# A change to a kernel

A Trainium2 kernel in Tile. Each change is traced through the code before it is run; then its result is given, and at the end why.

## The inputs

From the reference program:

~~~python
D_MODEL = 1024
BATCH = 1
SEQ = 512
DEPTH = 1
MIX_WIDTH = 256
CONV_K = 3
GMLP_GROUPS = 4
GMLP_CHUNK = 128
HEAD_DIM = 64
SB_HEADS = MIX_WIDTH // HEAD_DIM
FOX_HEADS = MIX_WIDTH // HEAD_DIM
Q_BLOCK = 128
N_BRANCH = 4
FFN_HIDDEN = -(-8 * D_MODEL // (3 * 256)) * 256
EPS = 1e-6
IN_SPLIT_SIZES = (MIX_WIDTH, MIX_WIDTH, MIX_WIDTH, 2 * MIX_WIDTH, MIX_WIDTH, MIX_WIDTH, MIX_WIDTH,
                  MIX_WIDTH, MIX_WIDTH, MIX_WIDTH, FOX_HEADS, N_BRANCH * D_MODEL)
N_IN = sum(IN_SPLIT_SIZES)
kernel_name = 'hybrid_gated_conv_gmlp_stickbreak_fox'
_drawn_inputs = setup_inputs
def setup_inputs(seed: int = 0) -> dict:
    key = jax.random.key(seed)
    ks = jax.random.split(key, 16)
    f32 = jnp.float32
    nrm = lambda k, shape: jax.random.normal(k, shape, f32)
    return {
        'x': nrm(ks[0], (BATCH, SEQ, D_MODEL)),
        'norm_mix_g': 1.0 + 0.05 * nrm(ks[1], (DEPTH, D_MODEL)),
        'w_in': nrm(ks[2], (DEPTH, D_MODEL, N_IN)) * D_MODEL ** -0.5,
        'w_conv': nrm(ks[3], (DEPTH, CONV_K, MIX_WIDTH)) * CONV_K ** -0.5,
        'w_spatial': nrm(ks[4], (DEPTH, GMLP_GROUPS, GMLP_CHUNK, GMLP_CHUNK)) * GMLP_CHUNK ** -0.5,
        'b_spatial': 1.0 + 0.1 * nrm(ks[5], (DEPTH, GMLP_GROUPS, GMLP_CHUNK)),
        'gmlp_ln_g': 1.0 + 0.05 * nrm(ks[6], (DEPTH, MIX_WIDTH)),
        'gmlp_ln_b': 0.02 * nrm(ks[7], (DEPTH, MIX_WIDTH)),
        'fox_q_norm_g': 1.0 + 0.05 * nrm(ks[8], (DEPTH, HEAD_DIM)),
        'fox_k_norm_g': 1.0 + 0.05 * nrm(ks[9], (DEPTH, HEAD_DIM)),
        'fox_forget_b': 2.0 + 0.5 * nrm(ks[10], (DEPTH, FOX_HEADS)),
        'w_branch': nrm(ks[11], (DEPTH, N_BRANCH, MIX_WIDTH, D_MODEL)) * MIX_WIDTH ** -0.5,
        'w_out': nrm(ks[12], (DEPTH, D_MODEL, D_MODEL)) * D_MODEL ** -0.5,
        'norm_ffn_g': 1.0 + 0.05 * nrm(ks[13], (DEPTH, D_MODEL)),
        'w_ffn_in': nrm(ks[14], (DEPTH, D_MODEL, 2 * FFN_HIDDEN)) * D_MODEL ** -0.5,
        'w_ffn_out': nrm(ks[15], (DEPTH, FFN_HIDDEN, D_MODEL)) * FFN_HIDDEN ** -0.5,
    }
def setup_inputs(seed=0):
    import zlib
    import numpy as np
    out = dict(_drawn_inputs(seed))
    spreads = {}
    factors = {'gmlp_ln_g': 5.007,
     'gmlp_ln_b': 8.0,
     'fox_q_norm_g': 8.0,
     'fox_k_norm_g': 7.116,
     'b_spatial': 2.746,
     'norm_ffn_g': 2.722}
    for name, (base, spread) in spreads.items():
        noise = np.random.default_rng([zlib.crc32(name.encode()), seed]).standard_normal(out[name].shape)
        drawn = base * np.exp(spread * noise) if base else spread * noise
        out[name] = __import__('jax').numpy.asarray(drawn.astype(out[name].dtype))
    for name, factor in factors.items():
        out[name] = (out[name] * factor).astype(out[name].dtype)
    return out
~~~

## The kernel

This version passes the check below.

~~~python
from contextlib import ExitStack
import numpy as np
import concourse.bass as bass
import concourse.tile as tile
from concourse import bacc, mybir
from concourse import bass_utils
from concourse.masks import make_identity
from concourse._compat import with_exitstack
F32 = mybir.dt.float32
F32R = mybir.dt.float32r
BF16 = mybir.dt.bfloat16
AF = mybir.ActivationFunctionType
ALU = mybir.AluOpType
AX = mybir.AxisListType
P = 128
T = 512
D = 1024
KT = D // P
NT = T // P
MIX = 256
HD = 64
HEADS = 4
NB = 4
FFN = 2816
FK = FFN // P
FH = FK // 2
EPS = 1e-6
NEG = -1e30
UNITS = 8
WARM = 11
JO = [0, 512, 896, 1152]
JN = 1280
OFF = dict(cb=0, cc=256, cx=512, u=768, gv=1024, sbq=1280, sbk=1536, sbv=1792,
           fxq=2048, fxk=2304, fxv=2560, f=2816, gate=2820)
C_G1, C_G2, C_CONV, C_GQ, C_GK, C_BF = 0, 8, 16, 22, 23, 24
C_LNG, C_LNB, C_BS = 28, 284, 540
N_SMALL = 796
MIXED = (("cc", 0), ("cx", 0), ("fxq", 0), ("cb", 0), ("fxk", 0), ("cc", 1), ("fxq", 1), ("cx", 1), ("fxk", 1), ("cb", 1))
def unit_stream():
    s = []
    def block(m, col, ks):
        for k in ks:
            s.append((m, k, col))
    for k in range(KT):
        for nm in ("sbq", "sbk"):
            for b in range(2):
                s.append(("w_in", k, OFF[nm] + b * P))
    for nm, b in (("u", 0), ("u", 1)) + MIXED:
        block("w_in", OFF[nm] + b * P, range(KT))
    for n in range(NB):
        for d in range(KT):
            block("w_in", OFF["gate"] + n * D + d * P, range(KT))
            block(f"w_branch{n}", d * P, range(2))
    for d in range(KT):
        block("w_out", d * P, range(KT))
    for half in range(2):
        ks = range(half * FH, (half + 1) * FH)
        for j in ks:
            block("w_ffn_in", j * P, range(KT))
            block("w_ffn_in", FFN + j * P, range(KT))
        for d in range(KT):
            block("w_ffn_out", d * P, ks)
    return s
STREAM = unit_stream()
NCHUNK = -(-len(STREAM) // UNITS)
@with_exitstack
def mixer_kernel(ctx, tc, xT, units, wt1, wt2, wsT, small, out):
    nc = tc.nc
    V, S, G, PE = nc.vector, nc.scalar, nc.gpsimd, nc.tensor
    const = ctx.enter_context(tc.tile_pool(name="const", bufs=1))
    wpool = ctx.enter_context(tc.tile_pool(name="wpool", bufs=3))
    slots = ctx.enter_context(tc.tile_pool(name="slots", bufs=1))
    sm = ctx.enter_context(tc.tile_pool(name="sm", bufs=4))
    psum = ctx.enter_context(tc.tile_pool(name="psum", bufs=1, space=bass.MemoryType.PSUM))
    BUFS = dict(xg=16, y=18, att=4, aug=6, mrg=8, tmp=6, gt=4)
    uid = [0]
    def nm(p):
        uid[0] += 1
        return f"{p}_{uid[0]}"
    def slot(tag, dtype=F32):
        return slots.tile([P, T], dtype, tag=tag, bufs=BUFS[tag], name=nm(tag))
    def big(dtype=F32):
        return slots.tile([P, JN + NT * HEADS], dtype, tag="big", bufs=4, name=nm("big"))
    def js(j):
        return slice(JO[j], JO[j] + T - j * P)
    def bank(tag="g"):
        return psum.tile([P, T], F32, tag=tag, bufs=dict(g=3, a=5)[tag], name=nm("ps"))
    def f(t):
        return t.bitcast(F32)
    def split(dst_hi, dst_lo, src):
        S.activation(dst_hi, src, AF.Copy)
        V.tensor_tensor(dst_lo, src, f(dst_hi), op=ALU.subtract)
    def mm3(ps, a, b, start, stop, b_late=False):
        (ah, al), (bh, bl) = a, b
        if b_late:
            PE.matmul(out=ps, lhsT=ah, rhs=bh, start=start, stop=False)
            PE.matmul(out=ps, lhsT=al, rhs=bh, start=False, stop=False)
            PE.matmul(out=ps, lhsT=ah, rhs=bl, start=False, stop=stop)
            return
        PE.matmul(out=ps, lhsT=ah, rhs=bh, start=start, stop=False)
        PE.matmul(out=ps, lhsT=ah, rhs=bl, start=False, stop=False)
        PE.matmul(out=ps, lhsT=al, rhs=bh, start=False, stop=stop)
    chunks = {}
    def load_units(c, part, parts):
        if part == 0:
            chunks[c] = (wpool.tile([P, UNITS * P], F32, tag="raw", bufs=3, name=nm("raw")),
                         wpool.tile([P, UNITS * P], F32R, tag="whi", name=nm("whi")),
                         wpool.tile([P, UNITS * P], F32R, tag="wlo", bufs=2, name=nm("wlo")))
        n = UNITS * P // parts
        raw, hi, lo = (t[:, part * n:(part + 1) * n] for t in chunks[c])
        nc.sync.dma_start(out=raw, in_=units[c, :, part * n:(part + 1) * n])
        split(hi, lo, raw)
    pos = [0]
    def next_unit(expect):
        u = pos[0]
        assert STREAM[u] == expect, (STREAM[u], expect)
        pos[0] += 1
        c, j = divmod(u, UNITS)
        parts = 2 if c < KT // 2 else 1
        if j % (UNITS // parts) == 0:
            load_units(c, j * parts // UNITS, parts)
        _, hi, lo = chunks[c]
        return hi[:, j * P:(j + 1) * P], lo[:, j * P:(j + 1) * P]
    warm = slot("tmp", BF16)
    V.memset(warm, 0.0)
    one = const.tile([P, 1], F32, name="one")
    V.memset(one, 1.0)
    S.activation(one, one, AF.Copy)
    warm_ps = bank("g")
    for _ in range(WARM):
        PE.matmul(out=warm_ps, lhsT=warm[:, 0:P], rhs=warm, start=True, stop=True)
    sml = const.tile([P, N_SMALL], F32, name="sml")
    nc.sync.dma_start(out=sml[:, 0:C_LNG], in_=small[:, 0:C_LNG])
    xs, xh, xl = [], [], []
    def load_x(k):
        x_k = slot("y")
        nc.sync.dma_start(out=x_k, in_=xT[k * P:(k + 1) * P, :])
        xs.append(x_k)
    ssum = slot("mrg")
    def x_parts(k):
        x_k, g = xs[k], sml[:, C_G1 + k:C_G1 + k + 1]
        hi, lo = slot("xg", F32R), slot("xg", F32R)
        if k:
            S.activation(hi, x_k, AF.Copy, scale=g)
        else:
            V.tensor_scalar(hi, x_k, g, None, op0=ALU.mult)
        V.scalar_tensor_tensor(lo, x_k, g, f(hi), op0=ALU.mult, op1=ALU.subtract)
        xh.append(hi)
        xl.append(lo)
    def x_square(k):
        sq = slot("tmp") if k else ssum
        S.activation(sq, xs[k], AF.Square)
        if k:
            V.tensor_tensor(ssum, ssum, sq, op=ALU.add)
    ident = const.tile([P, P], F32, name="ident")
    make_identity(nc, ident)
    ident_b = const.tile([P, P], BF16, name="ident_b")
    V.tensor_copy(ident_b, ident)
    meanm = const.tile([P, 1], F32, name="meanm")
    V.memset(meanm, 1.0 / D)
    ones_f = const.tile([P, P], F32, name="ones_f")
    V.memset(ones_f, 1.0)
    tri = const.tile([P, P], F32, name="tri")
    G.affine_select(out=tri, in_=ones_f, compare_op=ALU.is_ge, fill=0.0, base=0,
                    pattern=[[1, P]], channel_multiplier=-1)
    ntri = const.tile([P, P], F32, name="ntri")
    negs = const.tile([P, P], F32, name="negs")
    V.memset(negs, -1.0)
    G.affine_select(out=ntri, in_=negs, compare_op=ALU.is_ge, fill=0.0, base=0,
                    pattern=[[-1, P]], channel_multiplier=1)
    ntri_r = const.tile([P, P], F32R, name="ntri_r")
    V.tensor_copy(ntri_r, ntri)
    negs_r = const.tile([P, P], F32R, name="negs_r")
    V.tensor_copy(negs_r, negs)
    zero = slot("tmp")[:, 0:P]
    V.memset(zero, 0.0)
    msk = slot("tmp")[:, 0:P]
    mask_sb = const.tile([P, P], BF16, name="mask_sb")
    G.affine_select(out=msk, in_=zero, compare_op=ALU.is_gt, fill=NEG, base=0,
                    pattern=[[1, P]], channel_multiplier=-1)
    V.tensor_copy(mask_sb, msk)
    msk2 = slot("tmp")[:, 0:P]
    mask_fx = const.tile([P, P], BF16, name="mask_fx")
    G.affine_select(out=msk2, in_=zero, compare_op=ALU.is_ge, fill=NEG, base=0,
                    pattern=[[-1, P]], channel_multiplier=1)
    V.tensor_copy(mask_fx, msk2)
    hm = slot("tmp")[:, 0:P]
    V.memset(hm, 0.0)
    V.memset(hm[0:HD, 0:HD], 1.0 / HD)
    V.memset(hm[HD:P, HD:P], 1.0 / HD)
    hm_r = const.tile([P, P], F32R, name="hm_r")
    V.tensor_copy(hm_r, hm)
    eps = const.tile([P, 1], F32, name="eps")
    V.memset(eps, EPS)
    def rms(ssum, name):
        ps = bank("a")
        for i in range(NT):
            PE.matmul(out=ps[:, i:i + 1], lhsT=ssum[:, i * P:(i + 1) * P], rhs=meanm, start=(i == 0),
                      stop=(i == NT - 1), skip_group_check=True)
        rc = const.tile([P, NT], F32, name=nm("rc"))
        S.activation(rc, ps[:, 0:NT], AF.Sqrt, bias=eps)
        V.reciprocal(rc, rc)
        ps = bank("a")
        for i in range(NT):
            PE.matmul(out=ps[:, i * P:(i + 1) * P], lhsT=rc[:, i:i + 1].broadcast_to([P, P]), rhs=ident,
                      start=(i == 0), stop=(i == NT - 1), skip_group_check=True)
        r = const.tile([P, T], F32, tag="rms", name=name)
        S.activation(r, ps, AF.Copy)
        return rc, r
    def proj_block(col, tag="g"):
        ps = bank(tag)
        for k in range(KT):
            mm3(ps, next_unit(("w_in", k, col)), (xh[k], xl[k]), k == 0, k == KT - 1)
        return ps
    ps_qk = {(n, b): bank("a") for n in ("sbq", "sbk") for b in range(2)}
    load_x(0)
    for k in range(KT):
        x_parts(k)
        for n in ("sbq", "sbk"):
            for b in range(2):
                unit = next_unit(("w_in", k, OFF[n] + b * P))
                mm3(ps_qk[n, b], unit, (xh[k], xl[k]), k == 0, k == KT - 1)
                if len(xs) == k + 1 < KT:
                    load_x(k + 1)
        x_square(k)
    nc.sync.dma_start(out=sml[:, C_LNG:], in_=small[:, C_LNG:])
    rc, r1 = rms(ssum, "r1")
    sb = {}
    for n in ("sbq", "sbk"):
        for b in range(2):
            sb[n, b] = slot("y")
            V.scalar_tensor_tensor(sb[n, b], ps_qk[n, b], HD ** -0.5 if n == "sbq" else 1.0, r1, op0=ALU.mult, op1=ALU.mult)
    y = {}
    for n in (1, 0, 2, 3):
        for b in range(2):
            y[n, b] = tuple(slot("att" if n == 2 else "y", F32R) for _ in range(2))
    u = []
    for b in range(2):
        t = slot("mrg")
        V.tensor_tensor(t, proj_block(OFF["u"] + b * P), r1, op=ALU.mult)
        S.activation(t, t, AF.Gelu_apprx_tanh)
        u.append(t)
    def token_group(wt, width, nk, banks):
        for c in range(KT // nk):
            raw = wpool.tile([P, nk * width], F32, tag="raw", bufs=3, name=nm("raw"))
            nc.sync.dma_start(out=raw, in_=wt[c])
            hi = wpool.tile([P, nk * width], F32R, tag="whi", name=nm("whi"))
            lo = wpool.tile([P, nk * width], F32R, tag="wlo", bufs=2, name=nm("wlo"))
            split(hi, lo, raw)
            for kk in range(nk):
                k = c * nk + kk
                ws = slice(kk * width, (kk + 1) * width)
                for i in range(NT):
                    ts = slice(i * P, (i + 1) * P)
                    mm3(banks[i][:, :width], (xh[k][:, ts], xl[k][:, ts]), (hi[:, ws], lo[:, ws]),
                        k == 0, k == KT - 1, True)
    def v_parts(banks, cs, name):
        hi = slots.tile([P, NT, MIX], F32R, tag="v", bufs=4, name=nm(name))
        lo = slots.tile([P, NT, MIX], F32R, tag="v", bufs=4, name=nm(name))
        for i in range(NT):
            r = rc[:, i:i + 1]
            S.activation(hi[:, i], banks[i][:, cs], AF.Copy, scale=r)
            V.scalar_tensor_tensor(lo[:, i], banks[i][:, cs], r, f(hi[:, i]), op0=ALU.mult, op1=ALU.subtract)
        v3 = const.tile([P, MIX], F32, name=nm(name))
        S.activation(v3, banks[3][:, cs], AF.Copy, scale=rc[:, 3:4])
        return hi, lo, v3
    t1 = [bank("a") for _ in range(NT)]
    token_group(wt1, 512, 2, t1)
    sbv = v_parts(t1, slice(256, 512), "sbv")
    vh = slots.tile([P, NT, MIX], F32R, tag="v", bufs=4, name="vh")
    vl = slots.tile([P, NT, MIX], F32R, tag="v", bufs=4, name="vl")
    gvs = []
    var = sm.tile([P, NT], F32, tag="var", bufs=1, name=nm("var"))
    for i in range(NT):
        if i % 2 == 0:
            pair = slot("tmp")
        gv = pair[:, (i % 2) * MIX:(i % 2 + 1) * MIX]
        mu = sm.tile([P, 1], F32, tag="mu", name=nm("mu"))
        S.activation(gv, t1[i][:, 0:MIX], AF.Gelu_apprx_tanh, scale=rc[:, i:i + 1], accum_out=mu)
        V.tensor_scalar_mul(mu, mu, 1.0 / MIX)
        V.tensor_scalar(gv, gv, mu, None, op0=ALU.subtract)
        sq = slot("tmp")
        S.activation(sq[:, 0:MIX], gv, AF.Square, accum_out=var[:, i:i + 1])
        gvs.append(gv)
    S.activation(var, var, AF.Sqrt, scale=1.0 / MIX, bias=eps)
    V.reciprocal(var, var)
    for i, gv in enumerate(gvs):
        V.scalar_tensor_tensor(gv, gv, var[:, i:i + 1], sml[:, C_LNG:C_LNG + MIX], op0=ALU.mult, op1=ALU.mult)
        V.tensor_tensor(gv, gv, sml[:, C_LNB:C_LNB + MIX], op=ALU.add)
        split(vh[:, i], vl[:, i], gv)
    wsr = slot("tmp").rearrange("p (g t) -> p g t", g=4)
    nc.scalar.dma_start(out=wsr, in_=wsT)
    wsm = slot("tmp").rearrange("p (g t) -> p g t", g=4)
    G.affine_select(out=wsm, in_=wsr, compare_op=ALU.is_ge, fill=0.0, base=0,
                    pattern=[[0, 4], [1, P]], channel_multiplier=-1)
    wsh = big(F32R)[:, 0:T].rearrange("p (g t) -> p g t", g=4)
    wsl = big(F32R)[:, 0:T].rearrange("p (g t) -> p g t", g=4)
    split(wsh, wsl, wsm)
    gq = const.tile([P, 1], F32, name="gq")
    V.tensor_scalar_mul(gq, sml[:, C_GQ:C_GQ + 1], HD ** -0.5)
    fx = {}
    def fox_block(n, b):
        t = slot("y")
        V.tensor_tensor(t, proj_block(OFF[n] + b * P), r1, op=ALU.mult)
        fx[n, b] = t
        sq = slot("tmp")
        S.activation(sq, t, AF.Square)
        sqh, sql = slot("tmp", F32R), slot("tmp", F32R)
        split(sqh, sql, sq)
        return n, t, sq, sqh, sql
    def fox_norm(n, t, sq, sqh, sql):
        ps = bank("g")
        PE.matmul(out=ps, lhsT=hm_r, rhs=sqh, start=True, stop=False)
        PE.matmul(out=ps, lhsT=hm_r, rhs=sql, start=False, stop=True)
        S.activation(sq, ps, AF.Sqrt, bias=eps)
        V.reciprocal(sq, sq)
        g = gq if n == "fxq" else sml[:, C_GK:C_GK + 1]
        V.scalar_tensor_tensor(t, t, g, sq, op0=ALU.mult, op1=ALU.mult)
    cv = {}
    def conv_block(n, b):
        ps = proj_block(OFF[n] + b * P)
        if n == "cc":
            cv[b] = slot("gt")
            V.tensor_tensor(cv[b], ps, r1, op=ALU.mult)
        elif n == "cx":
            cx, acc = slot("gt"), slot("gt")
            V.tensor_tensor(cx, ps, r1, op=ALU.mult)
            V.tensor_tensor(cx, cv[b], cx, op=ALU.mult)
            w = [sml[:, C_CONV + 3 * b + i:C_CONV + 3 * b + i + 1] for i in range(3)]
            V.tensor_scalar(acc, cx, w[2], None, op0=ALU.mult)
            V.scalar_tensor_tensor(acc[:, 1:], cx[:, :T - 1], w[1], acc[:, 1:], op0=ALU.mult, op1=ALU.add)
            V.scalar_tensor_tensor(acc[:, 2:], cx[:, :T - 2], w[0], acc[:, 2:], op0=ALU.mult, op1=ALU.add)
            V.tensor_tensor(acc, acc, r1, op=ALU.mult)
            cv[b] = acc
        else:
            V.tensor_tensor(cv[b], ps, cv[b], op=ALU.mult)
            split(*y[0, b], cv[b])
    def mixed(blocks):
        norm = None
        for n, b in blocks:
            if n in ("fxq", "fxk"):
                norm = fox_block(n, b)
            else:
                conv_block(n, b)
                if norm:
                    fox_norm(*norm)
                norm = None
    mixed(MIXED[:2])
    for b in range(2):
        for c2 in range(2):
            ps = bank("a")
            for c in range(2):
                ch = 2 * c2 + c
                cs = slice(b * P, (b + 1) * P)
                dst = ps[:, c * 256:(c + 1) * 256]
                wv = (wsh[:, 2 * b:2 * b + 2, :], wsl[:, 2 * b:2 * b + 2, :])
                (ah, al), (bh, bl) = (vh[:, ch, cs], vl[:, ch, cs]), wv
                PE.matmul(out=dst, lhsT=ah, rhs=bh, start=(c == 0), stop=False, skip_group_check=True)
                PE.matmul(out=dst, lhsT=ah, rhs=bl, start=False, stop=False, skip_group_check=True)
                PE.matmul(out=dst, lhsT=al, rhs=bh, start=False, stop=(c == 1), skip_group_check=True)
            for e in range(2):
                rows = slice(e * HD, (e + 1) * HD)
                src = ps.rearrange("p (c g t) -> p c g t", c=2, g=2)[rows, :, e, :]
                t = sm.tile([P, 2, P], F32, tag="mx", bufs=1, name=nm("mx"))
                bs = sml[rows, C_BS + b * P:C_BS + (b + 1) * P].unsqueeze(1).broadcast_to([HD, 2, P])
                uu = u[b].rearrange("p (c t) -> p c t", t=P)[rows, 2 * c2:2 * c2 + 2, :]
                V.tensor_tensor(t[rows], src, bs, op=ALU.add)
                V.tensor_tensor(uu, t[rows], uu, op=ALU.mult)
    for b in range(2):
        split(*y[1, b], u[b])
    t2 = [bank("a") for _ in range(NT)]
    token_group(wt2, 260, 4, t2)
    fxv = v_parts(t2, slice(0, 256), "fxv")
    fr = sm.tile([P, NT, HEADS], F32, tag="fr", bufs=1, name="fr")
    for i in range(NT):
        V.scalar_tensor_tensor(fr[:, i], t2[i][:, 256:260], rc[:, i:i + 1], sml[:, C_BF:C_BF + HEADS],
                               op0=ALU.mult, op1=ALU.add)
    def pv_store(ps, h, dst):
        b, e = divmod(h, 2)
        rows = slice(e * HD, (e + 1) * HD)
        hi, lo = dst[b]
        S.activation(hi[rows], ps[rows], AF.Copy)
        V.tensor_tensor(lo[rows], ps[rows], f(hi[rows]), op=ALU.subtract)
    lf = sm.tile([P, NT, HEADS], F32, tag="lf", bufs=1, name="lf")
    def sb_scores(h):
        b, e = divmod(h, 2)
        rows = slice(e * HD, (e + 1) * HD)
        other = slice((1 - e) * HD, (2 - e) * HD)
        q, k = sb["sbq", b], sb["sbk", b]
        ka, qa, ql = slot("aug", F32R), slot("aug", F32R), slot("aug", F32R)
        S.activation(ka[rows], k[rows], AF.Copy)
        S.activation(qa[rows], q[rows], AF.Copy)
        V.tensor_tensor(ka[other], k[rows], f(ka[rows]), op=ALU.subtract)
        V.tensor_copy(qa[other], f(qa[rows]))
        V.tensor_tensor(ql[rows], q[rows], f(qa[rows]), op=ALU.subtract)
        z = []
        t = big()
        for j in range(NT):
            n = T - j * P
            ks, qs = slice(j * P, (j + 1) * P), slice(j * P, T)
            ps = bank("a")
            PE.matmul(out=ps[:, 0:P], lhsT=ident_b, rhs=mask_sb, start=True, stop=False, skip_group_check=True)
            if j < 3:
                PE.matmul(out=ps[:, :n], lhsT=ka[:, ks], rhs=qa[:, qs], start=False, stop=False, skip_group_check=True)
                PE.matmul(out=ps[:, :n], lhsT=ka[rows, ks], rhs=ql[rows, qs], start=False, stop=True, skip_group_check=True)
            else:
                PE.matmul(out=ps[:, :n], lhsT=k[rows, ks], rhs=q[rows, qs], start=False, stop=True, skip_group_check=True)
            z.append(ps)
            S.activation(t[:, js(j)], ps[:, :n], AF.Abs)
        return z, t
    def sb_weights(h, z, t):
        n = JN
        if h == 0:
            n += NT * HEADS
            S.activation(t[:, JN:], fr.rearrange("p i h -> p (i h)"), AF.Abs)
        S.activation(t[:, :n], t[:, :n], AF.Exp, scale=-1.0)
        S.activation(t[:, :n], t[:, :n], AF.Ln, bias=one)
        if h == 0:
            V.scalar_tensor_tensor(lf, fr, 0.0, t[:, JN:].rearrange("p (i h) -> p i h", h=HEADS), op0=ALU.min, op1=ALU.subtract)
        for j in range(NT):
            V.scalar_tensor_tensor(t[:, js(j)], z[j][:, :T - j * P], 0.0, t[:, js(j)], op0=ALU.max, op1=ALU.add)
        sph, spl = big(F32R), big(F32R)
        split(sph[:, :JO[3]], spl[:, :JO[3]], t[:, :JO[3]])
        w = big()
        for i in range(NT - 1, -1, -1):
            for j in range(i, NT):
                dst = z[i][:, (j - i) * P:T - i * P]
                if j < 3:
                    m = ntri_r if j == i else negs_r
                    PE.matmul(out=dst, lhsT=m, rhs=sph[:, js(j)], start=False, stop=False, skip_group_check=True)
                    PE.matmul(out=dst, lhsT=m, rhs=spl[:, js(j)], start=False, stop=False, skip_group_check=True)
                else:
                    m = ntri if j == i else negs
                    PE.matmul(out=dst, lhsT=m, rhs=t[:, js(3)], start=False, stop=True, skip_group_check=True)
            S.activation(w[:, js(i)], z[i][:, :T - i * P], AF.Exp)
        wh, wl = big(F32R), big(F32R)
        for i in range(3):
            V.tensor_copy(wh[:, js(i)], w[:, js(i)])
            V.tensor_tensor(wl[:, js(i)], w[:, js(i)], f(wh[:, js(i)]), op=ALU.subtract)
        return w, wh, wl
    def sb_values(h, w, wh, wl):
        pv = bank("a")
        cs = slice(h // 2 * P, (h // 2 + 1) * P)
        vhi, vlo, v3 = sbv
        for i in range(3):
            mm3(pv[:, i * P:], (vhi[:, i, cs], vlo[:, i, cs]), (wh[:, js(i)], wl[:, js(i)]), i == 0, False, True)
        PE.matmul(out=pv[:, 3 * P:], lhsT=v3[:, cs], rhs=w[:, js(3)], start=False, stop=True)
        pv_store(pv, h, [y[2, 0], y[2, 1]])
    scores = sb_scores(0)
    for h in range(HEADS):
        weights = sb_weights(h, *scores)
        if h < HEADS - 1:
            scores = sb_scores(h + 1)
        sb_values(h, *weights)
    mixed(MIXED[2:])
    before = sm.tile([P, NT, HEADS], F32, tag="before", bufs=1, name="before")
    V.memset(before[:, 0], 0.0)
    for i in range(1, NT):
        V.tensor_tensor(before[:, i], before[:, i - 1], lf[:, i - 1], op=ALU.add)
    F_ps = bank("a")
    n = NT * HEADS
    PE.matmul(out=F_ps[:, :n], lhsT=tri, rhs=lf.rearrange("p i h -> p (i h)"), start=True, stop=False)
    PE.matmul(out=F_ps[:, :n], lhsT=ones_f, rhs=before.rearrange("p i h -> p (i h)"), start=False, stop=True)
    Fc = sm.tile([P, NT, HEADS], F32, tag="Fc", bufs=1, name="Fc")
    V.tensor_copy(Fc, F_ps[:, 0:NT * HEADS].rearrange("p (i h) -> p i h", h=HEADS))
    Fh = sm.tile([P, NT, HEADS], F32R, tag="Fh", bufs=1, name="Fh")
    V.tensor_copy(Fh, Fc)
    Fl = sm.tile([P, NT, HEADS], F32, tag="Fl", bufs=1, name="Fl")
    V.tensor_tensor(Fl, Fc, f(Fh), op=ALU.subtract)
    Frow = []
    for key in range(2):
        col = slot("tmp").rearrange("p (i h c) -> p i h c", i=NT, h=HEADS)
        V.memset(col, 0.0)
        V.memset(col[:, :, :, 2 * key:2 * key + 2], 1.0)
        for c, src in enumerate((f(Fh), Fl)):
            V.tensor_scalar_mul(col[:, :, :, 2 - 2 * key + c], src, -1.0 if key else 1.0)
        ps = bank("a")
        for i in range(NT):
            PE.transpose(out=ps[:, i * P:(i + 1) * P], in_=col[:, i].rearrange("p h c -> p (h c)"), identity=ident)
        row = slot("tmp", F32R)
        S.activation(row, ps, AF.Copy)
        Frow.append(row)
    def fox_head(h):
        b, e = divmod(h, 2)
        rows = slice(e * HD, (e + 1) * HD)
        other = slice((1 - e) * HD, (2 - e) * HD)
        q, k = fx["fxq", b], fx["fxk", b]
        qa, ka, qf, kf = (slot("aug", F32R) for _ in range(4))
        S.activation(qa[rows], q[rows], AF.Copy)
        S.activation(ka[rows], k[rows], AF.Copy)
        S.activation(qf[0:HD], q[rows], AF.Copy)
        V.tensor_tensor(qa[other], q[rows], f(qa[rows]), op=ALU.subtract)
        V.tensor_copy(ka[other], f(ka[rows]))
        V.tensor_tensor(kf[0:HD], k[rows], f(ka[rows]), op=ALU.subtract)
        V.tensor_copy(qf[HD:HD + 4], f(Frow[0][32 * h:32 * h + 4]))
        V.tensor_copy(kf[HD:HD + 4], f(Frow[1][32 * h:32 * h + 4]))
        return (qa, ka, qf, kf), (big(F32R), big(F32R), sm.tile([P, P], F32, tag="pt3", bufs=2, name=nm("pt3")))
    def fox_scores(i, qa, ka, qf, kf):
        n = (i + 1) * P
        qs = slice(i * P, n)
        ps = bank("a")
        PE.matmul(out=ps[:, qs], lhsT=ident_b, rhs=mask_fx, start=True, stop=False, skip_group_check=True)
        PE.matmul(out=ps[:, :n], lhsT=qa[:, qs], rhs=ka[:, :n], start=False, stop=False, skip_group_check=True)
        PE.matmul(out=ps[:, :n], lhsT=qf[0:HD + 4, qs], rhs=kf[0:HD + 4, :n], start=False, stop=True, skip_group_check=True)
        return ps
    def fox_weights(i, ps, pth, ptl, pt3):
        n = (i + 1) * P
        t = slot("tmp")
        nmx = sm.tile([P, 1], F32, tag="nmx", name=nm("nmx"))
        V.reduce_max(nmx, ps[:, :n], axis=AX.X)
        V.tensor_scalar_mul(nmx, nmx, -1.0)
        l = sm.tile([P, 1], F32, tag="l", name=nm("l"))
        S.activation(t[:, :n], ps[:, :n], AF.Exp, bias=nmx, accum_out=l)
        V.reciprocal(l, l)
        V.tensor_scalar_mul(t[:, :n], t[:, :n], l)
        tp = bank("a")
        for kb in range(i + 1):
            PE.transpose(out=tp[:, kb * P:(kb + 1) * P], in_=t[:, kb * P:(kb + 1) * P], identity=ident)
        for kb in range(i + 1):
            src = tp[:, kb * P:(kb + 1) * P]
            dq = slice(JO[kb] + (i - kb) * P, JO[kb] + (i - kb + 1) * P)
            if kb < 3:
                S.activation(pth[:, dq], src, AF.Copy)
                V.tensor_tensor(ptl[:, dq], src, f(pth[:, dq]), op=ALU.subtract)
            else:
                S.activation(pt3, src, AF.Copy)
    def fox_values(h, pth, ptl, pt3):
        b = h // 2
        pv = bank("a")
        cs = slice(b * P, (b + 1) * P)
        vhi, vlo, v3 = fxv
        for kb in range(3):
            mm3(pv[:, kb * P:], (vhi[:, kb, cs], vlo[:, kb, cs]), (pth[:, js(kb)], ptl[:, js(kb)]), kb == 0, False, True)
        PE.matmul(out=pv[:, 3 * P:], lhsT=v3[:, cs], rhs=pt3, start=False, stop=True)
        pv_store(pv, h, [y[3, 0], y[3, 1]])
    heads, steps = [fox_head(0)], [(h, i) for h in range(HEADS) for i in range(NT)]
    ps = fox_scores(0, *heads[0][0])
    for s, (h, i) in enumerate(steps):
        now = ps
        if i == NT - 1 and h < HEADS - 1:
            heads.append(fox_head(h + 1))
        if s + 1 < len(steps):
            h2, i2 = steps[s + 1]
            ps = fox_scores(i2, *heads[h2][0])
        fox_weights(i, now, *heads[h][1])
        if i == NT - 1:
            fox_values(h, *heads[h][1])
    merged, mg = [None] * KT, []
    def gates(n):
        for d in range(KT):
            t = slot("gt")
            V.tensor_tensor(t, proj_block(OFF["gate"] + n * D + d * P), r1, op=ALU.mult)
            S.activation(t, t, AF.Tanh, scale=0.5)
            ps = bank("g")
            for k in range(2):
                mm3(ps, next_unit((f"w_branch{n}", k, d * P)), y[n, k], k == 0, k == 1)
            if n == 0:
                merged[d] = slot("mrg")
                V.scalar_tensor_tensor(merged[d], t, 1.0, ps, op0=ALU.add, op1=ALU.mult)
            else:
                V.scalar_tensor_tensor(t, t, 1.0, ps, op0=ALU.add, op1=ALU.mult)
                V.tensor_tensor(merged[d], merged[d], t, op=ALU.add)
            if n == NB - 1:
                hi, lo = slot("y", F32R), slot("y", F32R)
                S.activation(hi, merged[d], AF.Copy, scale=0.5)
                V.scalar_tensor_tensor(lo, merged[d], 0.5, f(hi), op0=ALU.mult, op1=ALU.subtract)
                mg.append((hi, lo))
    for n in range(NB):
        gates(n)
    h1, hg = [], []
    hsum = slot("tmp")
    for d in range(KT):
        x_d = slot("tmp")
        nc.scalar.dma_start(out=x_d, in_=xT[d * P:(d + 1) * P, :])
        ps = bank("g")
        for k in range(KT):
            mm3(ps, next_unit(("w_out", k, d * P)), mg[k], k == 0, k == KT - 1)
        hd = slot("mrg")
        V.tensor_tensor(hd, ps, x_d, op=ALU.add)
        g = sml[:, C_G2 + d:C_G2 + d + 1]
        hi, lo = slot("xg", F32R), slot("xg", F32R)
        S.activation(hi, hd, AF.Copy, scale=g)
        V.scalar_tensor_tensor(lo, hd, g, f(hi), op0=ALU.mult, op1=ALU.subtract)
        if d:
            S.activation(x_d, hd, AF.Square)
            V.tensor_tensor(hsum, hsum, x_d, op=ALU.add)
        else:
            S.activation(hsum, hd, AF.Square)
        h1.append(hd)
        hg.append((hi, lo))
    _, r2 = rms(hsum, "r2")
    for half in range(2):
        ks = range(half * FH, (half + 1) * FH)
        a = {}
        for j in ks:
            gp = bank("g")
            for k in range(KT):
                mm3(gp, next_unit(("w_ffn_in", k, j * P)), hg[k], k == 0, k == KT - 1)
            t = slot("gt")
            V.tensor_tensor(t, gp, r2, op=ALU.mult)
            S.activation(t, t, AF.Silu)
            V.tensor_tensor(t, t, r2, op=ALU.mult)
            up = bank("g")
            for k in range(KT):
                mm3(up, next_unit(("w_ffn_in", k, FFN + j * P)), hg[k], k == 0, k == KT - 1)
            V.tensor_tensor(t, up, t, op=ALU.mult)
            a[j] = tuple(slot("att" if j - ks[0] < 2 else "y", F32R) for _ in range(2))
            split(*a[j], t)
        for d in range(KT):
            ps = bank("a")
            for j in ks:
                mm3(ps, next_unit(("w_ffn_out", j, d * P)), a[j], j == ks[0], j == ks[-1])
            parts = 2 if half and d == KT - 1 else 1
            for i in range(parts):
                cs = slice(i * T // parts, (i + 1) * T // parts)
                V.tensor_tensor(h1[d][:, cs], ps[:, cs], h1[d][:, cs], op=ALU.add)
                if half:
                    (nc.scalar if i else nc.sync).dma_start(out=out[d * P:(d + 1) * P, cs], in_=h1[d][:, cs])
    assert pos[0] == len(STREAM)
def pack(inputs):
    w = {n: np.asarray(inputs[n])[0] for n in
         ("norm_mix_g", "w_in", "w_conv", "w_spatial", "b_spatial", "gmlp_ln_g", "gmlp_ln_b", "fox_q_norm_g",
          "fox_k_norm_g", "fox_forget_b", "w_branch", "w_out", "norm_ffn_g", "w_ffn_in", "w_ffn_out")}
    mats = {"w_in": w["w_in"], "w_out": w["w_out"], "w_ffn_in": w["w_ffn_in"], "w_ffn_out": w["w_ffn_out"]}
    for n in range(NB):
        mats[f"w_branch{n}"] = w["w_branch"][n]
    units = np.zeros((NCHUNK, P, UNITS * P), np.float32)
    for u, (m, k, col) in enumerate(STREAM):
        c, j = divmod(u, UNITS)
        units[c, :, j * P:(j + 1) * P] = mats[m][k * P:(k + 1) * P, col:col + P]
    def cols(*names):
        size = dict(f=HEADS)
        return np.concatenate([w["w_in"][:, OFF[n]:OFF[n] + size.get(n, MIX)] for n in names], axis=1)
    def chunked(a, nk):
        n = a.shape[1]
        return np.ascontiguousarray(a.reshape(KT // nk, nk, P, n).transpose(0, 2, 1, 3).reshape(KT // nk, P, nk * n))
    small = np.zeros((P, N_SMALL), np.float32)
    small[:, C_G1:C_G1 + KT] = w["norm_mix_g"].reshape(KT, P).T
    small[:, C_G2:C_G2 + KT] = w["norm_ffn_g"].reshape(KT, P).T
    small[:, C_CONV:C_CONV + 6] = w["w_conv"].reshape(3, 2, P).transpose(2, 1, 0).reshape(P, 6)
    small[:, C_GQ] = np.tile(w["fox_q_norm_g"], 2)
    small[:, C_GK] = np.tile(w["fox_k_norm_g"], 2)
    small[:, C_BF:C_BF + HEADS] = w["fox_forget_b"][None, :]
    small[:, C_LNG:C_LNG + MIX] = w["gmlp_ln_g"][None, :]
    small[:, C_LNB:C_LNB + MIX] = w["gmlp_ln_b"][None, :]
    for g in range(4):
        b, e = divmod(g, 2)
        small[e * HD:(e + 1) * HD, C_BS + b * P:C_BS + (b + 1) * P] = w["b_spatial"][g][None, :]
    return {
        "xT": np.ascontiguousarray(np.asarray(inputs["x"])[0].T),
        "units": units,
        "wt1": chunked(cols("gv", "sbv"), 2),
        "wt2": chunked(cols("fxv", "f"), 4),
        "wsT": np.ascontiguousarray(w["w_spatial"].transpose(2, 0, 1)),
        "small": small,
    }
def kernel(**inputs):
    nc = bacc.Bacc("TRN2", target_bir_lowering=False, num_devices=1)
    arrays = pack(inputs)
    args = [nc.dram_tensor(n, a.shape, F32, kind="ExternalInput").ap() for n, a in arrays.items()]
    out = nc.dram_tensor("outT", (D, T), F32, kind="ExternalOutput").ap()
    with tile.TileContext(nc, schedule_with_timeline_sim=True) as tc:
        mixer_kernel(tc, *args, out)
    r = bass_utils.run_bass_kernel_spmd(nc, [arrays], core_ids=[0])
    return np.ascontiguousarray(r.results[0]["outT"].T)[None]
~~~

## The check

Each version is built for the chip and then run in the instruction-level simulator with its race detector on. The run must end, and the outputs must be finite and agree with the reference within bounds. A version can fail by a data race, a semaphore race, a deadlock, NaN or inf, wrong values, a read of memory that it has not written, or a refusal by the build. The simulator fills memory that was never written with NaN and refuses most reads of bytes that still belong to an earlier tile. Tile gives a tile its slot at its first write; tiles of one tag take their slots in the order in which the code first writes them, while other ready work may be reordered; a deadlock over slots is found when the kernel is built.

## Change 1, to the kernel above

~~~diff
--- before.py
+++ after.py
@@ -84,7 +84,7 @@
     def js(j):
         return slice(JO[j], JO[j] + T - j * P)
     def bank(tag="g"):
-        return psum.tile([P, T], F32, tag=tag, bufs=dict(g=3, a=5)[tag], name=nm("ps"))
+        return psum.tile([P, T], F32, tag=tag, bufs=dict(g=4, a=4)[tag], name=nm("ps"))
     def f(t):
         return t.bitcast(F32)
     def split(dst_hi, dst_lo, src):
~~~

### Trace

1. The diff has one hunk, in `bank`: `bufs=dict(g=3, a=5)[tag]` becomes `dict(g=4, a=4)[tag]`. Tag `g` gains a PSUM slot and tag `a` loses one. Every `bank("a")` user is touched: `ps_qk`, `rms`, `t1`, the gMLP mix, `t2`, `sb_scores`, `sb_values`, `F_ps`, the `Frow` transposes, the FoX steps and `w_ffn_out`. No shape, index or operand changes.

2. Space: a tile is `[P, T]` F32, 512 × 4 = 2048 bytes, one bank. Before: 3 + 5 = 8. After: 4 + 4 = 8. The Trainium skill's PSUM page gives 8 banks per partition, so the sum fits exactly and the build has no reason to refuse the allocation.

3. Tag `g` with four slots: `warm_ps`, `proj_block`, `fox_norm`, the `gates` products, `w_out` and the FFN `gp`/`up` all ran with three. Each tile is written by its matmuls and then read. A fourth slot only lengthens the distance before reuse, so it adds no wait.

4. Tag `a`, first use: `ps_qk = {(n, b): bank("a") for n in ("sbq", "sbk") for b in range(2)}` makes four tiles. At k=0, `mm3(ps_qk[n, b], unit, (xh[k], xl[k]), k == 0, k == KT - 1)` writes them in the order sbq0, sbq1, sbk0, sbk1, taking slots 1, 2, 3, 4. At k=4 the same four are still accumulating. At k=7 they get their stop. All four slots are now occupied.

5. What frees them? Their only reader is `V.scalar_tensor_tensor(sb[n, b], ps_qk[n, b], ..., r1, op0=ALU.mult, op1=ALU.mult)`. That instruction has `r1` as its second tensor, so it needs `r1` complete before any of the four banks is released.

6. Who produces `r1`? `rc, r1 = rms(ssum, "r1")` stands before that loop. Inside `rms`, `ps = bank("a")` is the fifth tile of the tag, first written by `PE.matmul(out=ps[:, i:i + 1], lhsT=ssum[...], rhs=meanm, ...)`. `rc` comes from its Sqrt. A second `ps = bank("a")`, the sixth tile, is written by the ident matmuls, and `S.activation(r, ps, AF.Copy)` writes `r1` from it.

7. With five slots: the fifth tile takes slot 5, is read by the Sqrt activation and released; the sixth reuses slot 5; `r1` is written, and the four scalings then release slots 1 to 4. With four slots, the fifth tile's first matmul needs a release of sbq0, sbq1, sbk0 or sbk1.

8. Could reordering break the circle? Every release needs a `scalar_tensor_tensor` that reads `r1`; `r1` needs the sixth tile; the sixth needs `rc`, hence the fifth tile; the fifth needs a release. These are data dependencies, so no reordering of ready work removes an edge. The spare `g` slot cannot serve, since slots belong to a tag. The circle closes on every schedule.

9. Later places, briefly. `t1` and `t2` hold four tiles each, and `v_parts`, the Gelu and `fr` read them without a further `a` tile, so they fit. The FoX loop holds `now`, the next `ps`, `tp` and `pv`: at most four.

10. Stick-breaking is another suspect: `scores = sb_scores(h + 1)` is written before `sb_values(h, *weights)`. For h=0, the four `z` banks of head 1 fill the tag and `pv` is a fifth. They are released by the Exp in `sb_weights(1)`, which needs `sph` and `spl` from `big`, with `bufs=4`. Live there are head 0's `w`, `wh`, `wl` and head 1's `t`; the first three are freed only by the matmuls into `pv`. This is a second circle, but it lies after the first.

11. Weighing: no value, address or operand rule is altered, and Tile supplies the ordering of reuse, so neither races nor wrong numbers are reached. The slot circle between `ps_qk` and `rms` is certain and comes first in code order. The forecast is that the build reports a deadlock over the `a` slots at the first `rms` matmul.

Verdict before the run: it deadlocks (chance of passing: 2 in 100).

### Result

The version deadlocked.

~~~text
DeadlockException: Deadlock detected!
Tile ps_55_340 (needed by I-341, InstMatmult from kernel.py::198) is waiting for a slot of tag 'a' of pool 'psum' (bufs=4); all of that tag's slots are held by ps_10_135, ps_11_136, ps_8_133, ps_9_134.
Tile whi_102_543 (needed by I-545, InstActivation from kernel.py::91) is waiting for a slot of tag 'whi' of pool 'wpool' (bufs=3); all of that tag's slots are held by whi_93_453, whi_96_483, whi_99_513.
Tile wlo_100_514 (needed by I-516, InstTensorTensor from kernel.py::92) is waiting for a slot of tag 'wlo' of pool 'wpool' (bufs=2); all of that tag's slots are held by wlo_94_454, wlo_97_484.
Tile raw_128_674 (needed by I-677, InstDMACopy from kernel.py::111) is waiting for a slot of tag 'raw' of pool 'wpool' (bufs=3); all of that tag's slots are held by raw_101_541, raw_123_641, raw_98_511.
If the tiles on a line above must be live at the same time, raise bufs= for their tag or give some of them another tag.
  line 662, in kernel: with tile.TileContext(nc, schedule_with_timeline_sim=True) as tc:
~~~

## Trying a fix

Steps 4 to 8 found it: ps_55_340 is the first `rms` tile, and ps_8_133 to ps_11_136 are `ps_qk`, filling tag 'a' (bufs=4). Step 10's `pv` circle would follow. Both `rms` tiles and that `pv` need tag `g`, which gained the slot.

~~~diff
--- before.py
+++ after.py
@@ -194,5 +194,5 @@
     V.memset(eps, EPS)
     def rms(ssum, name):
-        ps = bank("a")
+        ps = bank("g")
         for i in range(NT):
             PE.matmul(out=ps[:, i:i + 1], lhsT=ssum[:, i * P:(i + 1) * P], rhs=meanm, start=(i == 0),
@@ -201,5 +201,5 @@
         S.activation(rc, ps[:, 0:NT], AF.Sqrt, bias=eps)
         V.reciprocal(rc, rc)
-        ps = bank("a")
+        ps = bank("g")
         for i in range(NT):
             PE.matmul(out=ps[:, i * P:(i + 1) * P], lhsT=rc[:, i:i + 1].broadcast_to([P, P]), rhs=ident,
@@ -440,5 +440,5 @@
         return w, wh, wl
     def sb_values(h, w, wh, wl):
-        pv = bank("a")
+        pv = bank("g")
         cs = slice(h // 2 * P, (h // 2 + 1) * P)
         vhi, vlo, v3 = sbv
~~~

With `rms` on `g`, `r1` no longer waits for a `ps_qk` bank, and `pv` no longer waits for the next head's four `z` banks. In code order no more than four `a` tiles are then live, and the `g` tiles there are read before their slots are needed again. PSUM stays at 4 + 4 banks. The new risk is that later `g` tiles queue behind each `pv`, which its own matmuls and `pv_store` release. Chance of passing: 93 in 100.

The patched version passed the check.

The pass confirms that the build orders every tile with 4 + 4 banks, and the patch cures the fault; the patched version was not run on a chip. The `pv` hunk was not tested alone. "need tag `g`" is too strong: by the code, one `ps_qk` tile on `g` would leave the fourth `a` slot to both `rms` tiles in turn, and writing `sb_values` before `sb_scores(h + 1)` would leave a slot to `pv`; neither was run. The patch gives up some freedom: the later `g` tiles are first written after each `pv`.

## Why change 1 failed

The message gives the rule: a tile waits until a slot of its tag is free. A slot whose release depends on a later tile of the same tag cannot serve that tile. Before the change the fifth `a` slot broke this circle: it served both `rms` banks in turn, so `r1` was written and the four `ps_qk` slots were then released.

On a chip. The build stops while the instructions are being ordered, so no program exists and nothing reaches a chip.

The trace in hindsight. The forecast was right, by the true cause. Step 8 decided it, after steps 4 to 7 counted four held slots against a fifth tile.

Step 3 is false in "Each tile is written by its matmuls and then read": `warm_ps` is written 11 times and never read.

Step 8 is false in part in "These are data dependencies": the fifth tile's need of a release is a wait for a slot, and it stands on every schedule because tiles of one tag are first written in code order.

Step 10 is incomplete in "released by the Exp in `sb_weights(1)`, which needs `sph` and `spl`": for i = 3 the matmul uses `ntri` and `t[:, js(3)]`, so there it is not their values that are needed. That Exp needs a `big` slot for `w`, and tiles of one tag are first written in code order, `sph` and `spl` before `w`; the slots are held, so by the code the second circle still closes. The failing run stopped at the first circle, and no run showed the second alone. The kernel before the change lacks it, because its fifth `a` slot serves `pv`; in the patched version `pv` takes a `g` slot.

To carry over. When a change takes slots from a tag, count the tiles of that tag held by a reader that waits for a value computed through a further tile of the same tag; that tile needs a slot beyond them or another tag, or the code must change so that a held tile is released without it or so that it is first written before they fill the tag.
